# Transformer block: retention and forgetting attention, gated merge, SwiGLU feed-forward

A Trainium2 kernel in Tile, and a series of changes to it. Each change is traced through the code, then its result is given.

The kernel normalises the input, projects it, runs a retention branch and a forgetting-attention branch, merges both through sigmoid gates, and finishes with a gated feed-forward layer. Most matmul operands are split into a high and a low `F32R` part by ScalarE and VectorE, and `three` accumulates three matmuls per product in one PSUM bank. In the attention section `chain` lists 32 steps, eight per head pair: `fox_scores` makes one score tile, `fox_turn` turns it `LAG` steps later, and `fox_values` multiplies a whole pair by the values, while `fill` slips projection and gate matmuls in between. While `pinned[0]` is true, `in_order` holds TensorE's instructions to the order of the code. Tile orders all other reads and writes, and a tile that reuses a slot is written only when every access to the earlier tile is done.

## The kernel

This version passes the check below. Parts that the changes do not touch are left out, as marked.

~~~python
from contextlib import ExitStack
import numpy as np
import concourse.bass as bass
import concourse.tile as tile
from concourse import mybir
from concourse._compat import with_exitstack
F32 = mybir.dt.float32
F32R = mybir.dt.float32r
I32 = mybir.dt.int32
BF16 = mybir.dt.bfloat16
AF = mybir.ActivationFunctionType
ALU = mybir.AluOpType
AX = mybir.AxisListType
P = 128
D = 1024
S = 512
NT = S // P
NK = D // P
RH, RDK, RDV = 4, 64, 128
FH, FD = 8, 64
DFF = 2816
NF = DFF // P
EPS = 1e-6
MM3 = 3 / 2400.0
WARM = 8 * (512,) + 3 * (128,)
NEG = -1e30
PAD_CST, PAD_FTOK, PAD_SM = 104, 104, 32
C_GMIX = 0
C_GFFN = C_GMIX + NK
C_BF = C_GFFN + NK
C_GQ = C_BF + FH
C_GK = C_GQ + 1
C_ZETA = C_GK + 1
C_GCH = C_ZETA + RH
C_EARLY = C_GCH + 2
T_ID = 0
T_TRI = T_ID + P
T_MASK = T_TRI + P
C_TAB = T_MASK + P
C_COS = 0
C_SIN = C_COS + NT * 2 * 32
C_DEC = C_SIN + NT * 2 * 32
C_GRET = C_DEC + RH * P
C_XI = C_GRET + RH * RDV
C_LATE = C_XI + 2 * P
@with_exitstack
def block_kernel(ctx: ExitStack, tc, x, xT, c_early, c_tab, c_late, w_qf, w_tok, w_vg, w_a, w_y, w_o, w_gu, w_gl, w_dn, w_dh, out):
    nc = tc.nc
    PS = bass.MemoryType.PSUM
    tt, ts, stt = nc.vector.tensor_tensor, nc.vector.tensor_scalar, nc.vector.scalar_tensor_tensor
    act = nc.scalar.activation
    pinned = [False, None]
    def after(ins, prev):
        tc.add_manual_dep(ins.ins, prev.ins.name, mybir.DependencyInfo(mybir.DependencyClass.NoSync, mybir.DependencyReason.DATA), reason="order")
    def in_order(ins):
        if pinned[0]:
            if pinned[1] is not None:
                after(ins, pinned[1])
            pinned[1] = ins
    def mm(o, **kw):
        in_order(nc.tensor.matmul(o, **kw))
    def turn(o, src):
        in_order(nc.tensor.transpose(out=o, in_=src, identity=ident))
    def f32(ap):
        return ap.bitcast(F32)
    cst = tc.alloc_tile_pool(name="cst", bufs=1, side="left")
    wp = tc.alloc_tile_pool(name="wp", bufs=1, side="left")
    ftok = tc.alloc_tile_pool(name="ftok", bufs=1, side="left")
    rtok = tc.alloc_tile_pool(name="rtok", bufs=1, side="left")
    drp = tc.alloc_tile_pool(name="drp", bufs=1, space=bass.MemoryType.DRAM)
    rwk = tc.alloc_tile_pool(name="rwk", bufs=2, side="left")
    sm = ctx.enter_context(tc.tile_pool(name="sm", bufs=2, side="right"))
    hp = tc.alloc_tile_pool(name="hp", bufs=1, side="right")
    bp = tc.alloc_tile_pool(name="bp", bufs=1, side="right")
    ps = tc.alloc_tile_pool(name="ps", bufs=2, space=PS)
    def bank(tag):
        return ps.tile([P, 512], F32, name=tag, tag=tag, bufs={"acc": 4, "sc": 2, "tp": 2}[tag])
    ce = cst.tile([P, C_EARLY], F32, name="ce")
    ss1 = cst.tile([P, NT], F32, name="ss1")
    rstd1 = cst.tile([P, NT], F32, name="rstd1")
    ones = cst.tile([P, P], F32, name="ones")
    gq = cst.tile([P, 1], F32, name="gq")
    r1 = cst.tile([P, S], F32, name="r1")
    cst.tile([P, PAD_CST], F32, name="pad")
    sm.tile([P, PAD_SM], F32, name="pad", tag="pad", bufs=1)
    warm = rwk.tile([P, 512], BF16, name="warm")
    nc.vector.memset(warm, 0.0)
    cold = sm.tile([P, 2], F32, name="cold", tag="cold", bufs=1)
    nc.gpsimd.memset(cold, 0.0)
    ctab = cst.tile([P, C_TAB], F32, name="ctab")
    ident, tri, mask = (ctab[:, o:o + P] for o in (T_ID, T_TRI, T_MASK))
    def rsqrt(dst, ss, inv_n, shape, nm, pool=None, behind=None):
        v = (pool or sm).tile(shape, F32, name=nm + "v", tag=nm + "v", bufs=1 if pool else 2)
        yi = (pool or sm).tile(shape, I32, name=nm + "y", tag=nm + "y", bufs=1 if pool else 2)
        a = (pool or sm).tile(shape, F32, name=nm + "a", tag=nm + "a", bufs=1 if pool else 2)
        y = yi.bitcast(F32)
        first = ts(out=v, in0=ss, scalar1=inv_n, scalar2=EPS, op0=ALU.mult, op1=ALU.add)
        if behind is not None:
            after(first, behind)
        ts(out=yi, in0=v.bitcast(I32), scalar1=1, scalar2=None, op0=ALU.logical_shift_right)
        ts(out=yi, in0=yi, scalar1=-1.0, scalar2=float(0x5F3759DF), op0=ALU.mult, op1=ALU.add)
        for i in range(3):
            stt(out=a, in0=y, scalar=-0.5, in1=y, op0=ALU.mult, op1=ALU.mult)
            tt(out=a, in0=a, in1=v, op=ALU.mult)
            last = stt(out=dst if i == 2 else y, in0=a, scalar=1.5, in1=y, op0=ALU.add, op1=ALU.mult)
        return last
    for n in WARM:
        mm(bank("tp")[:, :n], lhsT=warm[:, 0:P], rhs=warm[:, :n], start=True, stop=True)
    WU, WP = 1056, 1152
    RAW, WB, SG, PT, CBUF = 2, 3, 14, 2, 2
    RF, CF, PF, SF, LAG = (5.72, 4.64, 5.6, 4.6, 11.2), (3.0, 2.0, 2.26, 4.0), 5.9, (0.63, 0.83, 1.57, 1.4), 3
    VF = 1.8
    raw_pools, part_pools, turns = [wp] * RAW, [wp] * WB, [0, 0]
    def next_pool(pools, n):
        pool = pools[turns[n] % len(pools)]
        turns[n] += 1
        return pool, pools.count(pool)
    def load_w(src, width=1024):
        pool, bufs = next_pool(raw_pools, 0)
        raw = pool.tile([P, WU if pool is wp else 1024], F32, name="raw", tag="raw", bufs=bufs)
        load_w.last = nc.sync.dma_start(out=raw[:, :width], in_=src)
        return raw
    def split_raw(raw, width=1024):
        pool, bufs = next_pool(part_pools, 1)
        h = pool.tile([P, WP if pool is wp else 1024], F32R, name="wh", tag="wh", bufs=bufs)
        l = pool.tile([P, WP if pool is wp else 1024], F32R, name="wl", tag="wl", bufs=bufs)
        split_raw.last = (nc.scalar.copy(out=h[:, :width], in_=raw[:, :width]),
                          tt(out=l[:, :width], in0=raw[:, :width], in1=f32(h)[:, :width], op=ALU.subtract))
        return h, l
    def split_w(src, width=1024):
        h, l = split_raw(begun.pop(0) if begun else load_w(src, width), width)
        if coming:
            begun.append(load_w(*coming.pop(0)))
        return h, l
    begun, coming = [], []
    def gmix(k):
        return ce[:, C_GMIX + k:C_GMIX + k + 1]
    def gffn(k):
        return ce[:, C_GFFN + k:C_GFFN + k + 1]
    def three(o, sh, sl, mh, ml, first, last):
        mm(o, lhsT=sh, rhs=mh, start=first, stop=False)
        mm(o, lhsT=sh, rhs=ml, start=False, stop=False)
        mm(o, lhsT=sl, rhs=mh, start=False, stop=last)
    def split_ps(src, h, l):
        nc.scalar.copy(out=h, in_=src)
        tt(out=l, in0=src, in1=f32(h), op=ALU.subtract)
    xh = hp.tile([P, NK, S], F32R, name="xh")
    xl = hp.tile([P, NK, S], F32R, name="xl")
    xf = [rtok.tile([P, 4, S], F32, name="xf", tag=f"rtok{i}") for i in range(2)]
    xs = [ftok.tile([P, 2, D], F32, name="xs", tag=n) for n in ("qf", "kf")]
    raws = [wp.tile([P, WU], F32, name="raw", tag="raw", bufs=RAW) for u in range(2)]
    spare = ftok.tile([P, 2, 1024], F32, name="spare", tag="vf")
    raws += [spare[:, u, :] for u in range(2)]
    first_units = [[wp.tile([P, WP], F32R, name=n, tag=n, bufs=WB) for n in ("wh", "wl")] for u in range(4)]
    for k in range(NK):
        u, cs = k // 2, slice(k % 2 * 512, k % 2 * 512 + 512)
        raw, xk, (h, l) = raws[u][:, cs], xf[k // 4][:, k % 4, :], first_units[u]
        load = nc.sync.dma_start(out=xk, in_=xT[:, k, :])
        if k == 0:
            nc.scalar.dma_start(out=ce, in_=c_early)
            nc.scalar.copy(out=cold[:, 0:1], in_=cold[:, 1:2])
        loads = (load, nc.sync.dma_start(out=raw, in_=w_tok[2, u, :, cs]))
        if k == 2:
            for load in loads:
                tc.add_manual_dep(load.ins, head.ins.name, mybir.DependencyInfo(mybir.DependencyClass.Sync, mybir.DependencyReason.DATA), reason="the first two pairs of tiles come alone")
# ... lines 166 to 186 left out
    blocks = [bp.tile([P, 2, 1024], F32, name=f"blk{b}") for b in range(4)]
    def load_block(b):
        for v in range(2):
            nc.sync.dma_start(out=blocks[b][:, v, :], in_=w_vg[b, v])
# ... lines 191 to 200 left out
    cl = rtok.tile([P, C_LATE], F32, name="cl")
# ... lines 202 to 205 left out
    def broadcast_cols(r, dst, wide=None, behind=None):
# ... lines 207 to 211 left out
        for t in range(NT):
            if wide is None:
                rb = sm.tile([P, P], F32, name="rb", tag="rb")
                ts(out=rb, in0=ones, scalar1=r[:, t:t + 1], scalar2=None, op0=ALU.mult)
            turn(pb[:, t * P:(t + 1) * P], rb if wide is None else wide[:, t, :])
        nc.scalar.copy(out=dst, in_=pb)
    def tok_group(src, evac, cuts=(512,), done=(), behind=None):
        u = 0
        for c, w in enumerate(cuts):
# ... lines 221 to 235 left out
    def run(gen):
        for _ in gen:
            pass
    class Fill:
        def __init__(self, *gens):
            self.gens, self.debt = list(gens), 0.0
        def step(self):
            while self.gens:
                c = next(self.gens[0], None)
                if c is not None:
                    return c
                self.gens.pop(0)
            return None
# ... lines 249 to 256 left out
        def until(self, left):
            while len(self.gens) > left:
                self.step()
    def evac_to(dst, func):
        def f(t, c, acc):
            act(out=dst[:, t, :], in_=acc, func=func, scale=rstd1[:, t:t + 1])
        return f
    rz = rtok.tile([P, NT, 512], F32, name="rz", tag="rz")
    def unit(group):
        return lambda u, width: w_tok[group, u]
    B12, B11, B21, B22 = blocks
    xv = [f.rearrange("p (j o) t -> p j o t", o=2) for f in xf]
    HS = S // 2
    A11, A12, A21, A22 = ((0, 0), (1, 0), (0, HS), (1, HS))
    sums = ftok.tile([P, 2, 4, HS], F32, name="sums", tag="vf")
    def x_sum(n, p, q, op, behind=None):
# ... lines 273 to 278 left out
        h = bp.tile([P, 4, HS], F32R, name="sh", tag="sh", bufs=2)
        l = bp.tile([P, 4, HS], F32R, name="sl", tag="sl", bufs=2)
        split_to_parts(sums[:, n], h, l)
        return lambda j, tp: tuple(f[:, j, tp * P:(tp + 1) * P] for f in (h, l))
    def split_to_parts(src, h, l):
        nc.scalar.copy(out=h, in_=src)
        tt(out=l, in0=src, in1=f32(h), op=ALU.subtract)
    def x_block(b):
        return lambda j, tp: tuple(f[:, 2 * j + b[0], b[1] + tp * P:b[1] + (tp + 1) * P] for f in (xh, xl))
# ... lines 288 to 296 left out
    def products(os, parts, stat, new, by_bank=False):
        steps = [(j, tp) for j in range(4) for tp in range(2)]
        for j, tp in sorted(steps, key=lambda s: s[1]) if by_bank else steps:
            h, l = parts[j // 2]
            cs = slice(j % 2 * 512, j % 2 * 512 + 512)
            sh, sl = stat(j, tp)
            for n, (a, b) in enumerate(((sh, h), (sl, h), (sh, l))):
                mm(os[tp], lhsT=a, rhs=b[:, cs], start=new and j + n == 0, stop=j == 3 and n == 2, skip_group_check=not new)
    def squares(t, behind):
        junk = ftok.tile([P, D], BF16, name="junk", tag="sq", bufs=1)
        one = act(out=junk, in_=xs[t // 2][:, t % 2, :], func=AF.Square, accum_out=ss1[:, t:t + 1])
        after(one, behind)
        return one
    def add_to(block, v, other, behind=None):
        one = tt(out=block[:, v, :], in0=block[:, v, :], in1=other[:, v, :], op=ALU.add)
        if behind is not None:
            after(one, behind)
# ... lines 314 to 328 left out
    us = [ftok.tile([P, 4, 512], F32, name="u", tag=n) for n in ("qf", "kf")]
# ... lines 330 to 333 left out
    turn_of = [t1_low]
    def queue(ins):
        after(ins, turn_of[0])
        turn_of[0] = ins
        return ins
    def half(block, v):
        parts = split_raw(block[:, v, :])
        queue(split_raw.last[1])
        return parts
    def sum_half(block, v, other):
        queue(tt(out=block[:, v, :], in0=block[:, v, :], in1=other[:, v, :], op=ALU.add))
    def x_parts(n, p, q, op):
        for i in range(2):
            to = sums[:, n, 2 * i:2 * i + 2, :]
            p_, q_ = (to if b is None else xv[i][:, :, b[0], b[1]:b[1] + HS] for b in (p, q))
            queue(tt(out=to, in0=p_, in1=q_, op=op))
    def x_low(n):
        h = bp.tile([P, 4, HS], F32R, name="sh", tag="sh", bufs=2)
        l = bp.tile([P, 4, HS], F32R, name="sl", tag="sl", bufs=2)
        nc.scalar.copy(out=h, in_=sums[:, n])
        queue(tt(out=l, in0=sums[:, n], in1=f32(h), op=ALU.subtract))
        return lambda j, tp: tuple(f[:, j, tp * P:(tp + 1) * P] for f in (h, l))
# ... lines 356 to 385 left out
    wide = ftok.tile([P, NT, P], F32, name="wide", tag="sq", bufs=1)
    vr = rtok.tile([P, NT, 512], F32, name="vr", tag="rtok0")
    gs = rtok.tile([P, NT, 512], F32, name="gs", tag="rtok1")
# ... lines 389 to 396 left out
    turn_act = [split_raw.last[0]]
    def act_queue(ins):
        after(ins, turn_act[0])
        turn_act[0] = ins
    def scaled(o, bank_, t):
        act_queue(act(out=o, in_=bank_, func=AF.Copy, scale=rstd1[:, t:t + 1]))
    def gate_of(t):
        act_queue(act(out=gs[:, t, :], in_=gs[:, t, :], func=AF.Silu, scale=rstd1[:, t:t + 1]))
# ... lines 405 to 418 left out
    orp = tc.alloc_tile_pool(name="orp", bufs=1, side="right")
    sgp = tc.alloc_tile_pool(name="sgp", bufs=1, side="right")
    orh = orp.tile([P, RH, S], F32R, name="orh")
    orl = orp.tile([P, RH, S], F32R, name="orl")
# ... lines 423 to 430 left out
    def ret_rotate(t):
# ... lines 432 to 435 left out
        rot = rwk.tile([P, 512], F32, name="rot", tag="rot")
        r5 = rot.rearrange("p (a h s d) -> p a h s d", a=2, h=RH, s=2)
        ta = rwk.tile([P, 2, RH, 32], F32, name="ta", tag="ta", bufs=1)
        tb = rwk.tile([P, 2, RH, 32], F32, name="tb", tag="tb", bufs=1)
        first = gp.tensor_tensor(out=ta, in0=z1, in1=c, op=ALU.mult)
        if t == 0:
            tc.add_manual_dep(first.ins, last_low.ins.name, mybir.DependencyInfo(mybir.DependencyClass.Sync, mybir.DependencyReason.DATA), reason="GpSimd's part comes behind most of the sums")
        gp.tensor_tensor(out=tb, in0=z2, in1=s, op=ALU.mult)
        gp.tensor_tensor(out=r5[:, :, :, 0, :], in0=ta, in1=tb, op=ALU.subtract)
        td = rwk.tile([P, 2, RH, 32], F32, name="td", tag="ta", bufs=1)
        tcc = rwk.tile([P, 2, RH, 32], F32, name="tcc", tag="tb", bufs=1)
# ... lines 447 to 449 left out
        kz = rwk.tile([P, 256], F32, name="kz", tag="kz")
# ... lines 451 to 453 left out
    def ret_turn(t):
        rot = ret[t]["rot"]
        rT = rwk.tile([P, 6, P], F32, name="rT", tag="rT")
# ... lines 457 to 462 left out
    def ret_scores(t):
        rT, kz = ret[t]["rT"], ret[t]["kz"]
        sT = rwk.tile([P, 512], F32, name="sT", tag="sT")
# ... lines 466 to 472 left out
        if t < NT - 1:
# ... lines 474 to 477 left out
            sn = rwk.tile([P, 2, P], F32, name="sn", tag="sn")
# ... lines 479 to 497 left out
    def ret_norm(t):
        o = ret[t]["o"]
        o = [o[h % 2][:, (h // 2) * P:(h // 2 + 1) * P] for h in range(RH)]
        mv = sm.tile([P, RH, 2], F32, name="mv", tag="mv")
        bs = sm.tile([P, RH, 6], F32, name="bs", tag="bs")
        r4 = sm.tile([P, RH], F32, name="r4", tag="r4")
# ... lines 504 to 509 left out
        og = rwk.tile([P, 512], F32, name="og", tag="og")
        for h in range(RH):
            hs = slice(h * P, (h + 1) * P)
            ts(out=og[:, hs], in0=o[h], scalar1=mv[:, h, 0:1], scalar2=r4[:, h:h + 1], op0=ALU.subtract, op1=ALU.mult)
        ret[t].update(og=og)
    def ret_out(t):
        og = ret[t]["og"]
        after(gp.tensor_tensor(out=gs[:, t, :], in0=gs[:, t, :], in1=gret, op=ALU.mult), ret[1]["rotated"])
        tt(out=og, in0=og, in1=gs[:, t, :], op=ALU.mult)
        pt = bank("tp")
        for h in range(RH):
            turn(pt[:, h * P:(h + 1) * P], og[:, h * P:(h + 1) * P])
        tq = slice(t * P, (t + 1) * P)
        split_ps(pt.rearrange("p (h q) -> p h q", h=RH), orh[:, :, tq], orl[:, :, tq])
    vf = ftok.tile([P, NT, FH * FD], F32, name="vf", tag="vf")
    qf = ftok.tile([P, NT, FH * FD], F32, name="qf", tag="qf")
    kf = ftok.tile([P, NT, FH * FD], F32, name="kf", tag="kf")
    fz = ftok.tile([P, NT, FH], F32, name="fz")
    def head_norm(z):
        s8 = sm.tile([P, NT, FH], F32, name="s8", tag="s8")
        def one(t):
            sq = ftok.tile([P, 512], F32, name="sq", tag="sq", bufs=1)
            act(out=sq, in_=z[:, t, :], func=AF.Square)
            nc.vector.tensor_reduce(out=s8[:, t, :], in_=sq.rearrange("p (h d) -> p h d", h=FH), axis=AX.X, op=ALU.add)
            if t == NT - 1:
                r8 = sm.tile([P, NT, FH], F32, name="r8", tag="r8")
                rsqrt(r8.rearrange("p t h -> p (t h)"), s8.rearrange("p t h -> p (t h)"), 1.0 / FD, [P, NT * FH], "n8")
                for u in range(NT):
                    z3 = z[:, u, :].rearrange("p (h d) -> p h d", h=FH)
                    gp.tensor_tensor(out=z3, in0=z3, in1=r8[:, u, :].rearrange("p (h o) -> p h o", o=1).broadcast_to([P, FH, FD]), op=ALU.mult)
                normed.append(z)
        return one
    normed = []
    qnorm, knorm = head_norm(qf), head_norm(kf)
    def evac_qf(t, c, acc):
        sc = rstd1[:, t:t + 1]
        act(out=qf[:, t, c * 256:c * 256 + 256], in_=acc[:, 0:256], func=AF.Copy, scale=sc)
        if c:
            fox["fz"] = stt(out=fz[:, t, :], in0=acc[:, 256:264], scalar=sc, in1=ce[:, C_BF:C_BF + FH], op0=ALU.mult, op1=ALU.add)
            qnorm(t)
    def evac_kf(t, c, acc):
        act(out=kf[:, t, :], in_=acc, func=AF.Copy, scale=rstd1[:, t:t + 1])
        knorm(t)
    def fox_bias(h):
        cb = fwk.tile([P, S], F32, name="cb", tag="cb", bufs=CBUF)
        nc.sync.dma_start(out=cb, in_=cd[h:h + 1, :].broadcast_to([P, S]))
        return cb
    ra, rb = slice(0, FD), slice(FD, P)
    def turn_heads(z, ts_=range(NT)):
        if 0 in ts_:
            turn_heads.sq = rtok.tile([P, 4, 4, NT, 32], F32, name="zsq", tag="rz")
        for t in ts_:
            nc.vector.transpose(out=turn_heads.sq.rearrange("p b a t j -> p a b t j")[:, :, :, t, :], in_=z[:, t, :].rearrange("p (a b j) -> p a b j", a=4, b=4))
    def put_heads(z, sq, name):
        zd = drp.tile([4, 32, 4, 512], F32, name="zd", tag="zd" + name)
        zt = z.rearrange("p t f -> p (t f)").rearrange("p (u c j) -> p u c j", c=4, j=32)
        for c in range(4):
            put = nc.sync.dma_start(out=zd[:, :, c, :].rearrange("b j x -> j b x"), in_=sq[32 * c:32 * c + 32].rearrange("p b a t j -> p b (a t j)"))
            after(put, load_w.last)
        for c in range(4):
            nc.sync.dma_start(out=zt[:, :, c, :], in_=zd[:, :, c, :].rearrange("b j (u i) -> (b j) u i", i=32))
    def turn_q():
        if normed and "rotated" in ret[NT - 1]:
            if "q" not in fox:
                turn_heads(qf)
            elif fox["q"] == 2:
                put_heads(qf, turn_heads.sq, "q")
            fox["q"] = fox.get("q", 0) + 1
    def fox_prep(a, e, part):
        r, o = ((ra, rb), (rb, ra))[e]
        z, g = ((kf, gk), (qf, gq))[part]
        zr, gr = z[r, a, :], g[r]
        h = fwk.tile([P, S], F32R, name=("tk", "tq")[part], tag=f"{('tk', 'tq')[part]}{e}", bufs=1)
        act(out=h[r], in_=zr, func=AF.Copy, scale=gr)
        if part == 0:
            nc.sync.dma_start(out=f32(h)[o], in_=f32(h)[r])
        to = h[o] if part else kls[e][r]
        stt(out=to, in0=zr, scalar=gr, in1=f32(h)[r], op0=ALU.mult, op1=ALU.subtract)
        fox[("k", "q")[part], e] = h
    def fox_scores(a, e, i):
        tq, tk, kl = fox["q", e], fox["k", e], kls[e]
        if i == NT - 1:
            fox["cb"] = fox_bias(2 * a + e)
            fox["pT", a, e] = fwk.tile([P, 3 * 384 + S], F32, name="pT", tag="pT", bufs=PT)
        cb = fox["cb"]
        n = (i + 1) * P
        m = max(n, 256)
        qs = slice(i * P, n)
        gp.tensor_tensor(out=cb[:, qs], in0=cb[:, qs], in1=mask, op=ALU.add)
        sc = bank("sc")
        mm(sc[:, :m], lhsT=tq[:, qs], rhs=tk[:, :m], start=True, stop=False)
        mm(sc[:, :m], lhsT=tq[:, qs], rhs=kl[:, :m], start=False, stop=True)
        pr = fwk.tile([P, n], F32, name="pr", tag=f"pr{i}", bufs=1)
        nm = sm.tile([P, 1], F32, name="nm", tag="nm", bufs=4)
        rs = sm.tile([P, 1], F32, name="rs", tag="rs", bufs=4)
        ri = sm.tile([P, 1], F32, name="ri", tag="ri", bufs=4)
        nc.vector.tensor_tensor_reduce(out=pr[:, :n], in0=cb[:, :n], in1=sc[:, :n], scale=-1.0, scalar=3e38,
                                       op0=ALU.add, op1=ALU.min, accum_out=nm)
        fox["last"] = act(out=pr[:, :n], in_=pr[:, :n], func=AF.Exp, scale=-1.0, bias=nm, accum_out=rs)
        nc.vector.reciprocal(out=ri, in_=rs)
        ts(out=pr[:, :n], in0=pr[:, :n], scalar1=ri, scalar2=None, op0=ALU.mult)
        fox["pr", a, e, i] = pr
    def fox_turn(a, e, i):
        pr, pT = fox["pr", a, e, i], fox["pT", a, e]
        pt = bank("tp")
        for j in range(i + 1):
            turn(pt[:, j * P:(j + 1) * P], pr[:, j * P:(j + 1) * P])
        row = pT[:, i * P:(i + 1) * P]
        dst = bass.AP(tensor=row.tensor, offset=row.offset, ap=[row.ap[0], [384, i + 1], [1, P]])
        src = pt[:, :(i + 1) * P].rearrange("p (j q) -> p j q", j=i + 1)
        if i == 3:
            nc.vector.tensor_copy(out=dst, in_=src)
        else:
            nc.scalar.copy(out=dst, in_=src)
    def fox_values(a):
        av = bank("sc")
        for j in range(NT):
            for e in range(2):
                mm(av[e * FD:(e + 1) * FD, j * P:], lhsT=vf[:, j, (2 * a + e) * FD:(2 * a + e + 1) * FD],
                   rhs=fox["pT", a, e][:, j * 512:j * 384 + 512], start=j == 0, stop=j == NT - 1)
        split_ps(av, ofh[:, a, :], ofl[:, a, :])
    def feat(src, nu, mh, ml, evac):
        accs = [bank("acc") for _ in range(2)]
        for k in range(4 * nu):
            if k % 4 == 0:
                h, l = split_w(src(k // 4))
            for m2 in range(2):
                fs = slice(k % 4 * 256 + m2 * P, k % 4 * 256 + m2 * P + P)
                three(accs[m2], h[:, fs], l[:, fs], mh[:, k, :], ml[:, k, :], k == 0, k == 4 * nu - 1)
                if k == 4 * nu - 1:
                    evac(m2, accs[m2])
                yield S * MM3
    sig = {}
    def gates(mp, which=(0, 1)):
        for g in which:
            def evac(m2, acc):
                sg = sgp.tile([P, S], F32, name="sg", tag="sg", bufs=SG)
                tt(out=sg, in0=acc, in1=r1, op=ALU.mult)
                sig[g, 2 * mp + m2] = sg
            yield from feat(lambda u: w_a[g, mp, u], 2, xh, xl, evac)
    pinned[0] = True
    fill = Fill(tok_group(lambda u, width: w_qf[u, :, :width], evac_qf, (256, 264), (queue_q,), turn_act[0]),
                tok_group(unit(1), evac_kf), tok_group(unit(0), evac_to(vf, AF.Copy)), gates(0), gates(1), gates(2), gates(3, (0,)))
    coming += [(w_qf[u, :, :w * 4], w * 4) for u, w in ((1, 256), (2, 264), (3, 264))] + [(w_tok[g, u], 1024) for g in (1, 0) for u in range(4)]
    begun += [load_w(*coming.pop(0)) for _ in range(2)]
    ret_rotate(0)
    fill(RF[0])
    broadcast_cols(rstd1, r1, wide, turn_of[0])
    ret_turn(0)
    ret_rotate(1)
    fill(RF[1])
    ret_scores(0)
    for t in range(NT):
        fill(RF[2])
        if t + 1 < NT:
            ret_turn(t + 1)
            if t + 2 < NT:
                ret_rotate(t + 2)
        if t:
            fill(RF[3])
            ret_out(t - 1)
        turn_q()
        fill(RF[3])
        turn_q()
        ret_values(t)
        if t + 1 < NT:
            ret_scores(t + 1)
        ret_norm(t)
    fill(RF[4])
    ret_out(NT - 1)
    turn_q()
    turn_heads(kf, range(2))
    fill.until(5)
    turn_q()
    turn_heads(kf, range(2, NT))
    fzf = fz.rearrange("p t h -> p (t h)")
    fa = ftok.tile([P, NT * FH], F32, name="fa")
    lf = ftok.tile([P, NT, FH], F32, name="lf")
    lff = lf.rearrange("p t h -> p (t h)")
    stt(out=fa, in0=fzf, scalar=-1.0, in1=fzf, op0=ALU.mult, op1=ALU.max)
    act(out=fa, in_=fa, func=AF.Exp, scale=-1.0)
    act(out=fa, in_=fa, func=AF.Ln, bias=1.0)
    stt(out=lff, in0=fzf, scalar=0.0, in1=fa, op0=ALU.min, op1=ALU.subtract)
    lp = ftok.tile([P, NT - 1, FH], F32, name="lp")
    nc.vector.tensor_copy(out=lp[:, 0, :], in_=lf[:, 0, :])
    for j in range(1, NT - 1):
        tt(out=lp[:, j, :], in0=lp[:, j - 1, :], in1=lf[:, j, :], op=ALU.add)
    fill(CF[0])
    cps = bank("tp")
    mm(cps[:, :NT * FH], lhsT=tri, rhs=lff, start=True, stop=False)
    mm(cps[:, FH:NT * FH], lhsT=ones, rhs=lp.rearrange("p t h -> p (t h)"), start=False, stop=True)
    cs = ftok.tile([P, NT, FH], F32, name="cs")
    ftok.tile([P, PAD_FTOK], F32, name="pad")
    nc.vector.tensor_copy(out=cs, in_=cps[:, 0:NT * FH].rearrange("p (t h) -> p t h", t=NT))
    put_heads(kf, turn_heads.sq, "k")
    rwk.release()
    rtok.release()
    fill(CF[1])
    pc = bank("tp")
    for t in range(NT):
        turn(pc[0:FH, t * P:(t + 1) * P], cs[:, t, :])
    cT = ftok.tile([FH, S], F32, name="cT", tag="sq", bufs=1)
    nc.vector.tensor_scalar_mul(cT, pc[0:FH, :], -1.0)
    cd = drp.tile([FH, S], F32, name="cd")
    nc.sync.dma_start(out=cd, in_=cT)
    fwk = tc.alloc_tile_pool(name="fwk", bufs=2, side="left")
    ofp = tc.alloc_tile_pool(name="ofp", bufs=1, side="right")
    kls = [fwk.tile([P, S], F32R, name="kl", tag=f"kl{e}", bufs=1) for e in range(2)]
    for e, o in enumerate((rb, ra)):
        gp.memset(f32(kls[e])[o], 0.0)
    fill(CF[2])
    for part in range(2):
        fox_prep(0, 0, part)
    fill(CF[3])
    fill(PF)
    ofh = ofp.tile([P, 4, S], F32R, name="ofh")
    ofl = ofp.tile([P, 4, S], F32R, name="ofl")
    chain = [(a, e, i) for a in range(4) for e in range(2) for i in reversed(range(NT))]
    for s in range(len(chain) + LAG + 2):
        if s < len(chain) and s % 8 < 2:
            fox_prep(s // 8, 1, s % 8)
        if s % 8 in (4, 5) and s // 8 < 3:
            fox_prep(s // 8 + 1, 0, s % 8 - 4)
        if s < len(chain):
            fox_scores(*chain[s])
        v = s - LAG - 1
        if v >= 0 and v % 8 == 7:
            fill(VF + 2.0 * (v == len(chain) - 1))
            if v == 7:
                fill.until(4)
            fox_values(v // 8)
        if LAG <= s < len(chain) + LAG:
            fox_turn(*chain[s - LAG])
        fill(SF[chain[s][2]] if s < len(chain) else SF[0] + 0.8)
    fill.until(3)
    pinned[0] = False
    fwk.release()
    ftok.release()
    mgp = tc.alloc_tile_pool(name="mgp", bufs=1, side="left")
    mgh = mgp.tile([P, NK, S], F32R, name="mgh")
    mgl = mgp.tile([P, NK, S], F32R, name="mgl")
    for mp in range(4):
        if mp > 0:
            fill.until(3 - mp)
            if mp == 3:
                run(gates(mp, (1,)))
        ys = []
        for g, (yh, yl) in enumerate(((orh, orl), (ofh, ofl))):
            run(feat(lambda u: w_y[g, mp], 1, yh, yl, lambda m2, acc: ys.append(acc)))
        for m2 in range(2):
            m = 2 * mp + m2
            s0, s1 = sig[0, m], sig[1, m]
            for sg in (s0, s1):
                after(act(out=sg, in_=sg, func=AF.Sigmoid), fox["last"])
            tt(out=s0, in0=ys[m2], in1=s0, op=ALU.mult)
            tt(out=s1, in0=ys[2 + m2], in1=s1, op=ALU.mult)
            tt(out=s0, in0=s0, in1=s1, op=ALU.add)
            nc.scalar.copy(out=mgh[:, m, :], in_=s0)
            tt(out=mgl[:, m, :], in0=s0, in1=f32(mgh)[:, m, :], op=ALU.subtract)
    ofp.release()
# ... lines 770 to 772 left out
    HT = S // 2
    xp = tc.alloc_tile_pool(name="xp", bufs=1, side="right")
    x1 = xp.tile([P, NK, S], F32, name="x1")
    xfh = [xp.tile([P, 7, HT], F32R, name="xfh", tag=f"xfh{j}") for j in range(4)]
    xfl = [xp.tile([P, 7, HT], F32R, name="xfl", tag=f"xfl{j}") for j in range(4)]
    s4 = xp.tile([P, 4, HT], F32, name="s4", tag="s4")
    wq = tc.alloc_tile_pool(name="wq", bufs=1, side="right")
    tmp = tc.alloc_tile_pool(name="tmp", bufs=1, side="left")
# ... lines 781 to 783 left out
    for i in range(4):
        nc.sync.dma_start(out=x1[:, 2 * i:2 * i + 2, :], in_=xT[:, 2 * i:2 * i + 2, :])
    def split_x(j, at, f):
        cast = nc.scalar.copy(out=xfh[j][:, at, :], in_=f)
        tt(out=xfl[j][:, at, :], in0=f, in1=f32(xfh[j])[:, at, :], op=ALU.subtract)
        return cast
    def x_sums(j):
        fx = tmp.tile([P, 7, HT], F32, name="fx", tag="fx")
        for m2 in range(2):
            act(out=fx[:, 2 * m2:2 * m2 + 2, :], in_=x1[:, 2 * j + m2, :].rearrange("p (s t) -> p s t", s=2), func=AF.Copy, scale=gffn(2 * j + m2))
        tt(out=fx[:, S1, :], in0=fx[:, A21, :], in1=fx[:, A22, :], op=ALU.subtract)
        tt(out=fx[:, S2, :], in0=fx[:, S1, :], in1=fx[:, A11, :], op=ALU.subtract)
# ... lines 796 to 798 left out
    for mp in range(4):
        def evac_o(m2, acc):
# ... lines 801 to 808 left out
            else:
                sq2 = tmp.tile([P, S], F32, name="sq2", tag="sq2")
# ... lines 811 to 816 left out
    GROUPS = [512] * 5 + [256]
    ring, fq = [0], None
    def pair_tile(pool, dt, name, tag):
        return pool.tile([P, 2, 1024], dt, name=name, tag=tag)
    def load_group(g, which):
        w = GROUPS[g]
        for b in which:
            block = pair_tile(fq if b == B21 and g % 2 else wq, F32, f"b{b}", "b2f" if b == B21 and g % 2 else f"b{b}")
            raws[g][b] = [block[:, v, :2 * w] for v in range(2)]
            for v in range(2):
                nc.sync.dma_start(out=raws[g][b][v], in_=w_gu[g, b, v] if w == 512 else w_gl[b, v])
    def ring_parts():
        i = ring[0] % 3
        ring[0] += 1
        hl = pair_tile(fq if i == 2 else wq, F32R, "ps", f"r{i}")
        return [hl[:, v, :] for v in range(2)]
# ... lines 833 to 842 left out
    def sum_of(g, b, c, v):
        queue(tt(out=raws[g][b][v], in0=raws[g][b][v], in1=raws[g][c][v], op=ALU.add))
        return raws[g][b][v]
    def sums_in_parts(g, b, c):
        return [part(f) for f in [sum_of(g, b, c, v) for v in range(2)]]
# ... lines 848 to 855 left out
    HALF = 8
    parts_of = {}
    def h_tile(k):
        return pf[:, :, k, :]
    def prepare(k):
# ... lines 861 to 870 left out
        if n % 4 == 2:
            prepare.hl = wq.tile([P, 4, S], F32R, name="hl", tag="b2")
        hl = (xp.tile([P, 2, S], F32R, name="hl", tag="s4") if n % 4 == 0 else fq.tile([P, 2, S], F32R, name="hl", tag="b2f") if n % 4 == 1
# ... lines 874 to 880 left out
    def p_sums(j):
        fx = wq.tile([P, 4, HT], F32, name="fx", tag="b1")
# ... lines 883 to 900 left out
    fq = tc.alloc_tile_pool(name="fq", bufs=1, side="left")
    fq.tile([P, 64], F32, name="pad")
# ... lines 903 to 906 left out
    def put_h(g, cs):
        for c in cs:
            pb = bank("tp")
            for t in range(NT):
                turn(pb[:, t * P:(t + 1) * P], hs[g][t][:, c * P:(c + 1) * P])
            nc.scalar.copy(out=h_tile(4 * g + c), in_=pb.rearrange("p (s t) -> p s t", s=2))
    SQUARES = range(5)
    def turn_squares(g, t, pinned_=True):
        to = squares[g, t // 2].rearrange("p b c t j -> p c b t j")[:, :, :, t % 2, :]
        turned = nc.vector.transpose(out=to, in_=hs[g][t].rearrange("p (c b j) -> p c b j", c=4, b=4))
        return queue(turned) if pinned_ else turned
    def place_of_squares(g, half):
        squares[g, half] = xp.tile([P, 4, 4, 2, 32], F32, name="squares", tag="s4")
    def put_squares(g, half, which=range(16)):
        for i in which:
            a, b = i // 4, i % 4
            to = pf[32 * b:32 * b + 32, half, 4 * g:4 * g + 4, :].rearrange("p c (t a j) -> p (c t) a j", t=2, a=4)
            nc.sync.dma_start(out=to[:, :, a, :], in_=squares[g, half][32 * a:32 * a + 32, b].rearrange("p c t j -> p (c t) j"))
    squares = {}
    us_all = [fq.tile([P, 4, 512], F32, name=f"us{tp}", tag=f"us{tp}") for tp in range(2)]
    pinned[0] = True
    for g, w in enumerate(GROUPS):
        def u_(tp, slot):
            if w == 512:
                return us_all[tp][:, slot, :]
            return us_all[tp][:, 1 + slot // 2 * 2, slot % 2 * w:slot % 2 * w + w]
        x_, z_, y_ = [bank("acc") for _ in range(2)], [bank("acc") for _ in range(2)], [bank("sc") for _ in range(2)]
        def keep(slot, os, behind=None):
            for tp in range(2):
                copy = nc.scalar.copy(out=u_(tp, slot), in_=os[tp][:, :w])
                if behind:
                    after(copy, behind)
        if g == 0:
# ... lines 940 to 945 left out
            fp = tc.alloc_tile_pool(name="fp", bufs=1, side="left")
            pf = fp.tile([P, 2, NF, HT], F32, name="pf")
# ... lines 948 to 971 left out
        def gate_0():
            for tp in range(2):
                queue(tt(out=u_(tp, 0), in0=y_[tp][:, :w], in1=u_(tp, 0), op=ALU.add))
                act(out=u_(tp, 0), in_=u_(tp, 0), func=AF.Silu, scale=rstd2[:, tp:tp + 1])
# ... lines 976 to 1030 left out
    def whole(k, ms):
        h, l, ph, pl = parts_of[k]
        for m in ms:
            fs = slice(m * P, (m + 1) * P)
            three(accs[m], h[:, fs], l[:, fs], ph, pl, k == HALF, k == NF - 1)
            if k == NF - 1:
                tt(out=x1[:, m, :], in0=accs[m], in1=x1[:, m, :], op=ALU.add)
# ... lines 1038 to 1043 left out
    for k in range(HALF + 2, NF):
        prepare(k)
        if k - HALF - 2 in (0, 2):
            half = (k - HALF - 2) // 2
            name = ("xfh", "xfl")[half]
            squares[SQUARES[-1], half] = xp.tile([P, 7, HT], F32, name="squares", tag=name + "3")[:, 0:4, :].rearrange("p b (c t j) -> p b c t j", c=4, t=2)
            for t in range(2):
                after(turn_squares(SQUARES[-1], 2 * half + t, False), prepare.low)
        if k - HALF - 2 in (0, 4):
# ... lines 1053 to 1055 left out
            (xfh, xfl)[half][3] = xp.tile([P, 7, HT], F32R, name=name, tag=name + "3")
# ... lines 1057 to 1059 left out
    WT = {"raw": (4, F32, (fq, "us0"), (wq, "b3")), "ah": (3, F32R, (wq, "b1"), (fq, "b2f")), "al": (3, F32R, (fq, "r2"), (wq, "r1")), "t": (4, F32, (wq, "b0")),
          "c0": (4, F32R, (wq, "r0")), "c1": (4, F32R, (wq, "b2"))}
    seen = {}
    def wtile(name):
        n, dt, *places = WT[name]
        i = seen.get(name, 0)
        seen[name] = i + 1
        pool, tag = places[i % len(places)]
        return pool.tile([P, n, 512], dt, name=name, tag=tag)
    def split_to(src, tags):
        if len(tags) == 1:
            hl = wtile(tags[0])
# ... lines 1072 to 1075 left out
        return h, l
    def factors(src, behind=None):
        raw, t = wtile("raw"), wtile("t")
        t13, t24 = t[:, 0:2, :], t[:, 2:4, :]
# ... lines 1080 to 1091 left out
    def product(o, w, slot, new, js=range(4)):
        (h, l), i = w
        for j in js:
            fs = slice(j * P, (j + 1) * P)
            for n, (st, mv) in enumerate(((h, xfh), (h, xfl), (l, xfh))):
                first = new and j == 0 and n == 0
                mm(o, lhsT=st[:, i, fs], rhs=mv[j][:, slot, :], start=first, stop=j == 3 and n == 2, skip_group_check=not new)
# ... lines 1099 to 1116 left out
    def quarters(q, y, z, u):
        tt(out=q[:, 0, :], in0=y, in1=u[:, 0, :], op=ALU.add)
        tt(out=q[:, 2, :], in0=z, in1=u[:, 1, :], op=ALU.subtract)
        tt(out=q[:, 3, :], in0=u[:, 3, :], in1=u[:, 2, :], op=ALU.subtract)
    u2 = fq.tile([P, 2, 4, HT], F32, name="u2", tag="us1")
    def u_tile():
        turns_u[0] += 1
        return u2[:, turns_u[0] % 2]
    turns_u = [0]
    ws = [factors(w_dh[0])]
    for g in range(4):
# ... lines 1128 to 1139 left out
        u = u_tile()
        def put(i):
            nc.sync.dma_start(out=rows[i // 2][:, i % 2 * HT:i % 2 * HT + HT], in_=o[:, i, :])
        product(x, w["B11"], A11, True)
# ... lines 1144 to 1168 left out
def _constants():
# ... lines 1170 to 1176 left out
    def rope(a):
        a = a.astype(f).reshape(NT, P, half).transpose(1, 0, 2)
        return np.stack([a, a * f(RDK ** -0.5)], 2).reshape(P, NT * 2 * half)
    diff = idx[None, :] - idx[:, None]
    dec = [np.where(diff >= 0, ex(np.maximum(diff, 0) * lg[h]), 0).astype(f) for h in range(RH)]
    xi = np.stack([np.concatenate([np.tile(ex((idx + f(1)) * lg[2 * a + e]), (RDK, 1)) for e in range(2)]) for a in range(2)], 1).reshape(P, 2 * P)
# ... lines 1183 to 1191 left out
_CONST = _constants()
_OUTS = [((D, S), "float32")]
def _layout(i):
    a = {k: np.asarray(v) for k, v in i.items()}
    f = np.float32
    early = np.concatenate([
        a["g_mix"][0].reshape(NK, P).T, a["g_ffn"][0].reshape(NK, P).T,
        np.broadcast_to(a["b_forget"][0], (P, FH)),
        np.tile(a["g_fox_q"][0], 2)[:, None], np.tile(a["g_fox_k"][0], 2)[:, None], _CONST["zeta"], _CONST["gch"]], 1)
    tab = np.concatenate([_CONST["ident"], _CONST["tri"], _CONST["mask"]], 1)
    late = np.concatenate([_CONST["cos"], _CONST["sin"], _CONST["dec"], np.broadcast_to(a["g_ret_norm"][0], (P, RH * RDV)), _CONST["xi"]], 1)
    w = a["w_in"][0]
    def tok(m):
        return m.reshape(4, 2, P, m.shape[1]).transpose(0, 2, 1, 3).reshape(4, P, -1)
    def fm(m):
        k, n = m.shape
        return m.reshape(k // 512, 4, P, n // 256, 256).transpose(3, 0, 2, 1, 4).reshape(n // 256, k // 512, P, 1024)
    def halves(m):
        k, n = m.shape
        v = m.reshape(k // 256, 2, P, n // 256, 2, P)
        v = np.stack([v[:, 0, :, :, 1], v[:, 0, :, :, 0], v[:, 1, :, :, 0], v[:, 1, :, :, 1]])
        return v.transpose(3, 2, 0, 1, 4).reshape(n // 256, P, 4, k // 2)
    def pair_blocks(a0, a1):
        v = np.stack([m.reshape(2, 2, 2, P, -1)[:, :, o] for o, m in ((0, a1), (0, a0), (1, a0), (1, a1))])
        return v.transpose(0, 1, 3, 2, 4).reshape(4, 2, P, -1)
    qf = np.zeros((4, P, 4 * 264), f)
    for u in range(4):
        c = w[u % 2 * 512:u % 2 * 512 + 512, 1536 + u // 2 * 256:1792 + u // 2 * 256]
        if u // 2:
            c = np.concatenate([c, w[u % 2 * 512:u % 2 * 512 + 512, 3072:3080]], 1)
        qf[u, :, :4 * c.shape[1]] = c.reshape(4, P, -1).transpose(1, 0, 2).reshape(P, -1)
    r = {
        "x": a["x"][0], "xT": a["x"][0].T.reshape(NK, P, S).transpose(1, 0, 2),
        "c_early": early, "c_tab": tab, "c_late": late,
        "w_qf": qf,
        "w_tok": np.stack([tok(w[:, c:c + 512]) for c in (2560, 2048, 0)]),
        "w_vg": pair_blocks(w[:, 512:1024], w[:, 1024:1536]),
        "w_a": np.stack([fm(w[:, 3080:4104]), fm(w[:, 4104:5128])]),
        "w_y": np.stack([fm(a["w_ret_o"][0])[:, 0], fm(a["w_fox_o"][0])[:, 0]]),
        "w_o": fm(a["w_out"][0]),
        "w_gu": np.stack([pair_blocks(*(a[n][0][:, c:c + 512] for n in ("w_gate", "w_up"))) for c in range(0, 2560, 512)]),
        "w_gl": pair_blocks(*(a[n][0][:, 2560:] for n in ("w_gate", "w_up"))),
        "w_dn": a["w_down"][0][1024:].reshape(NF - 8, P, 2, D // 2),
        "w_dh": halves(a["w_down"][0][:1024]),
    }
    return {k: np.ascontiguousarray(v) for k, v in r.items()}
def kernel(**inputs):
    import concourse.bacc as _bacc
    from concourse.bass_utils import run_bass_kernel_spmd as _run
    nc = _bacc.Bacc("TRN2", target_bir_lowering=False, num_devices=1)
    arrays, args = {}, []
    for name, v in _layout(inputs).items():
        arrays[f"in_{name}_dram"] = v
        args.append(nc.dram_tensor(f"in_{name}_dram", v.shape, mybir.dt.from_np(v.dtype), kind="ExternalInput").ap())
    for i, (shape, dtype) in enumerate(_OUTS):
        args.append(nc.dram_tensor(f"out_{i}_dram", shape, mybir.dt.from_np(np.dtype(dtype)), kind="ExternalOutput").ap())
    with tile.TileContext(nc) as tc:
        block_kernel(tc, *args)
    r = _run(nc, [arrays], core_ids=[0])
    return r.results[0]["out_0_dram"].T.reshape(1, S, D)
~~~

## The check

Each version is built for the chip and then run in the instruction-level simulator with its race detector on. The run must end, and the outputs must be finite and agree with the reference within bounds. A version can fail by a data race (a PSUM bank conflict among them), a semaphore race, a deadlock, NaN or inf, wrong values, a read of memory that it has not written, or a refusal by the build. The simulator fills memory that was never written with NaN and refuses most reads of bytes that still belong to an earlier tile. Tile gives a tile its slot at its first write; tiles of one tag take their slots in the order in which the code first writes them, while other ready work may be reordered; a deadlock over slots is found when the kernel is built.

## Change 1, to the kernel above

~~~diff
--- before.py
+++ after.py
@@ -107,9 +107,9 @@
     for n in WARM:
         mm(bank("tp")[:, :n], lhsT=warm[:, 0:P], rhs=warm[:, :n], start=True, stop=True)
     WU, WP = 1056, 1152
-    RAW, WB, SG, PT, CBUF = 2, 3, 14, 2, 2
-    RF, CF, PF, SF, LAG = (5.72, 4.64, 5.6, 4.6, 11.2), (3.0, 2.0, 2.26, 4.0), 5.9, (0.63, 0.83, 1.57, 1.4), 3
-    VF = 1.8
+    RAW, WB, SG, PT, CBUF = 2, 3, 14, 3, 2
+    RF, CF, PF, SF, LAG = (5.72, 4.64, 5.6, 4.6, 11.2), (3.0, 2.0, 2.26, 4.0), 5.9, (0.63, 0.83, 1.57, 1.4), 2
+    VF, VLAG = 1.8, 7
     raw_pools, part_pools, turns = [wp] * RAW, [wp] * WB, [0, 0]
     def next_pool(pools, n):
         pool = pools[turns[n] % len(pools)]
~~~

The change raises `PT` from 2 to 3, lowers `LAG` from 3 to 2, and adds a name `VLAG` that the printed code does not read. Two things are to be checked: whether the pool `fwk`, with a third `pT` slot, fits in SBUF beside the other open pools, and whether every `fox_turn` of a pair is issued before the `fox_values` that reads its `pT`.

`fwk` holds two `kl`, four `tk`/`tq` and two `cb` tiles of 2048 bytes each, `pr0` to `pr3` with 5120 bytes together, and now three `pT` of (3 * 384 + 512) * 4 = 6656 bytes. That is 41472 bytes, or 40.5 KiB, and 56.5 KiB with the 16 KiB of `ofp`. Both are opened after `rwk.release()` and `rtok.release()`. The printed tiles of `rwk` come to 26 KiB and those of `rtok` to 31 KiB, and both pools stood while `orp` and `sgp` were already open. The 57 KiB given back cover the 56.5 KiB.

Pair `a` is scored at steps 8a to 8a + 7, so with `LAG` 2 its last `fox_turn` is issued at 8a + 9. `v = s - LAG - 1` reaches `v % 8 == 7` at 8a + 10, one step later. The loop's 36 steps include 33 and 34 for the last pair.

Each single `pr{i}` slot is rewritten four steps after its scores, two steps after `fox_turn` read it. The next pair's first `pT` write comes at 8a + 10, behind `fox_values` in that step.

Verdict: it passes the check.

Result: the version passed the check.

## Change 2, on top of change 1

~~~diff
--- before.py
+++ after.py
@@ -555,6 +555,7 @@
         nc.sync.dma_start(out=cb, in_=cd[h:h + 1, :].broadcast_to([P, S]))
         return cb
     ra, rb = slice(0, FD), slice(FD, P)
+    TRI, PSQ = (0, 3, 5, 6), 2
     def turn_heads(z, ts_=range(NT)):
         if 0 in ts_:
             turn_heads.sq = rtok.tile([P, 4, 4, NT, 32], F32, name="zsq", tag="rz")
@@ -590,44 +591,58 @@
         tq, tk, kl = fox["q", e], fox["k", e], kls[e]
         if i == NT - 1:
             fox["cb"] = fox_bias(2 * a + e)
-            fox["pT", a, e] = fwk.tile([P, 3 * 384 + S], F32, name="pT", tag="pT", bufs=PT)
+            if e == 0:
+                fox["rs"] = sm.tile([P, 2, NT], F32, name="rs", tag="rs", bufs=2)
         cb = fox["cb"]
         n = (i + 1) * P
         m = max(n, 256)
         qs = slice(i * P, n)
         gp.tensor_tensor(out=cb[:, qs], in0=cb[:, qs], in1=mask, op=ALU.add)
-        sc = bank("sc")
+        sc = bank(("sc", "tp")[i % 2])
         mm(sc[:, :m], lhsT=tq[:, qs], rhs=tk[:, :m], start=True, stop=False)
         mm(sc[:, :m], lhsT=tq[:, qs], rhs=kl[:, :m], start=False, stop=True)
         pr = fwk.tile([P, n], F32, name="pr", tag=f"pr{i}", bufs=1)
         nm = sm.tile([P, 1], F32, name="nm", tag="nm", bufs=4)
-        rs = sm.tile([P, 1], F32, name="rs", tag="rs", bufs=4)
-        ri = sm.tile([P, 1], F32, name="ri", tag="ri", bufs=4)
         nc.vector.tensor_tensor_reduce(out=pr[:, :n], in0=cb[:, :n], in1=sc[:, :n], scale=-1.0, scalar=3e38,
                                        op0=ALU.add, op1=ALU.min, accum_out=nm)
-        fox["last"] = act(out=pr[:, :n], in_=pr[:, :n], func=AF.Exp, scale=-1.0, bias=nm, accum_out=rs)
-        nc.vector.reciprocal(out=ri, in_=rs)
-        ts(out=pr[:, :n], in0=pr[:, :n], scalar1=ri, scalar2=None, op0=ALU.mult)
+        fox["last"] = act(out=pr[:, :n], in_=pr[:, :n], func=AF.Exp, scale=-1.0, bias=nm, accum_out=fox["rs"][:, e, i:i + 1])
         fox["pr", a, e, i] = pr
     def fox_turn(a, e, i):
-        pr, pT = fox["pr", a, e, i], fox["pT", a, e]
-        pt = bank("tp")
-        for j in range(i + 1):
-            turn(pt[:, j * P:(j + 1) * P], pr[:, j * P:(j + 1) * P])
-        row = pT[:, i * P:(i + 1) * P]
-        dst = bass.AP(tensor=row.tensor, offset=row.offset, ap=[row.ap[0], [384, i + 1], [1, P]])
-        src = pt[:, :(i + 1) * P].rearrange("p (j q) -> p j q", j=i + 1)
-        if i == 3:
-            nc.vector.tensor_copy(out=dst, in_=src)
-        else:
-            nc.scalar.copy(out=dst, in_=src)
+        if i == NT - 1:
+            fox["sq"] = fwk.tile([P, 4, 10, 32], F32, name="psq", tag="psq", bufs=PSQ)
+        pr, to = fox["pr", a, e, i], fox["sq"].rearrange("p b c j -> p c b j")
+        squares_ = pr.rearrange("p (k b j) -> p k b j", b=4, j=32)
+        for k0, k1, step in ((0, min(i, 1), 3), (2, i, 1)):
+            if k1 >= k0:
+                c = TRI[k0] + i
+                nc.vector.transpose(out=to[:, c:c + (k1 - k0) * step + 1:step], in_=squares_[:, k0:k1 + 1])
+    def fox_put(a, e):
+        pd = drp.tile([4, 32, 4, 320], F32, name="pd", tag=f"pd{e}")
+        put = nc.sync.dma_start(out=pd.rearrange("g m b x -> (g m) (b x)"), in_=fox["sq"].rearrange("p b c j -> p (b c j)"))
+        after(put, load_w.last)
+        pT = fox["pT", a, e] = fwk.tile([P, 4, 320], F32, name="pT", tag="pT", bufs=PT)
+        for b in range(4):
+            nc.sync.dma_start(out=pT[32 * b:32 * b + 32], in_=pd[:, :, b, :].rearrange("g m x -> m g x"))
+        if e:
+            ri = sm.tile([P, 2, NT], F32, name="ri", tag="ri", bufs=2)
+            nc.vector.reciprocal(out=ri, in_=fox["rs"])
+            rd = drp.tile([2, NT, P], F32, name="rd", tag="rd")
+            after(nc.sync.dma_start(out=rd.rearrange("e i p -> p e i"), in_=ri), load_w.last)
+            rw = fox["rw", a] = fwk.tile([P, S], F32, name="rw", tag="rw", bufs=1)
+            for h, rows in enumerate((ra, rb)):
+                nc.sync.dma_start(out=rw[rows], in_=rd[h:h + 1].rearrange("o i p -> o (i p)").broadcast_to([FD, S]))
     def fox_values(a):
         av = bank("sc")
-        for j in range(NT):
+        o = av.rearrange("p (g i j) -> p g i j", g=4, i=NT)
+        for k in range(NT):
+            c = TRI[k] + k
             for e in range(2):
-                mm(av[e * FD:(e + 1) * FD, j * P:], lhsT=vf[:, j, (2 * a + e) * FD:(2 * a + e + 1) * FD],
-                   rhs=fox["pT", a, e][:, j * 512:j * 384 + 512], start=j == 0, stop=j == NT - 1)
-        split_ps(av, ofh[:, a, :], ofl[:, a, :])
+                mm(o[e * FD:(e + 1) * FD, :, k:, :].rearrange("p g i j -> p g (i j)"), lhsT=vf[:, k, (2 * a + e) * FD:(2 * a + e + 1) * FD],
+                   rhs=fox["pT", a, e][:, :, 32 * c:32 * (c + NT - k)], start=k == 0, stop=k == NT - 1)
+        o = o.rearrange("p g i j -> p i g j")
+        tt(out=o, in0=o, in1=fox["rw", a].rearrange("p (i g j) -> p i g j", i=NT, g=4), op=ALU.mult)
+        h, l = (f[:, a, :].rearrange("p (i g j) -> p i g j", i=NT, g=4) for f in (ofh, ofl))
+        split_ps(o, h, l)
     def feat(src, nu, mh, ml, evac):
         accs = [bank("acc") for _ in range(2)]
         for k in range(4 * nu):
@@ -725,22 +740,26 @@
     ofh = ofp.tile([P, 4, S], F32R, name="ofh")
     ofl = ofp.tile([P, 4, S], F32R, name="ofl")
     chain = [(a, e, i) for a in range(4) for e in range(2) for i in reversed(range(NT))]
-    for s in range(len(chain) + LAG + 2):
+    for s in range(len(chain) + VLAG):
         if s < len(chain) and s % 8 < 2:
             fox_prep(s // 8, 1, s % 8)
         if s % 8 in (4, 5) and s // 8 < 3:
             fox_prep(s // 8 + 1, 0, s % 8 - 4)
         if s < len(chain):
             fox_scores(*chain[s])
-        v = s - LAG - 1
+        v = s - VLAG
         if v >= 0 and v % 8 == 7:
-            fill(VF + 2.0 * (v == len(chain) - 1))
+            fill(VF)
             if v == 7:
                 fill.until(4)
             fox_values(v // 8)
         if LAG <= s < len(chain) + LAG:
             fox_turn(*chain[s - LAG])
+            if s % 4 == (LAG + 3) % 4:
+                fox_put(*chain[s - LAG][:2])
         fill(SF[chain[s][2]] if s < len(chain) else SF[0] + 0.8)
+    fill(VF)
+    fox_values(3)
     fill.until(3)
     pinned[0] = False
     fwk.release()
@@ -1238,7 +1257,7 @@
 def kernel(**inputs):
     import concourse.bacc as _bacc
     from concourse.bass_utils import run_bass_kernel_spmd as _run
-    nc = _bacc.Bacc("TRN2", target_bir_lowering=False, num_devices=1)
+    nc = _bacc.Bacc("TRN2", target_bir_lowering=False, num_devices=1, dynamic_dma_scratch_size=1024)
     arrays, args = {}, []
     for name, v in _layout(inputs).items():
         arrays[f"in_{name}_dram"] = v
~~~

The change turns the unnormalised `pr` by `nc.vector.transpose` and a DRAM round trip, and scales by the reciprocal row sums in `fox_values`. Two things are to be checked: whether the strided matmuls into `av` cover and accumulate each column exactly as `TRI` lays out `pT`, and whether `fox["rs"]`, when `fox_put` reads it, is the tile holding that pair's sums.

`fox_turn` puts key block `k` of query block `i` at square `TRI[k] + i`: 0 to 3 for `k` = 0, 4 to 6 for 1, 7 and 8 for 2, 9 for 3. `fox_values` starts at `c = TRI[k] + k`, which is 0, 4, 7, 9, and takes `NT - k` squares, just those of `i` from `k` to 3. The output `o[..., k:, :]` names the same `i`; `k` = 0 starts all 512 columns, later ones add. Coverage holds, and the two `e` lie in different partition quadrants.

`fox["rs"]` is one key for all pairs. `fox_scores` replaces it when `e == 0` and `i == NT - 1`, at steps 0, 8, 16 and 24. `fox_put` runs where `s % 4 == 1`, so for pair 0 and `e` = 1 it runs at step 9.

By then step 8 has bound the key to pair 1's new tile. Only `[:, 0, 3]` from step 8 and `[:, 0, 2]` from step 9 have an `accum_out` before `nc.vector.reciprocal(out=ri, in_=fox["rs"])`. That instruction reads all eight columns, so six are read unwritten, and pair 0's own sums are lost.

Verdict: it reads memory that it has not written, or goes out of bounds.

Result: the version read memory that it had not written, or went out of bounds.

~~~text
RuntimeError: Attempt to read data for sbuf tensor rs_1992 (id: 283) accessed memory that's partially uninitialized
~~~

## Change 3, on top of change 1

~~~diff
--- before.py
+++ after.py
@@ -555,6 +555,7 @@
         nc.sync.dma_start(out=cb, in_=cd[h:h + 1, :].broadcast_to([P, S]))
         return cb
     ra, rb = slice(0, FD), slice(FD, P)
+    TRI, PSQ = (0, 3, 5, 6), 2
     def turn_heads(z, ts_=range(NT)):
         if 0 in ts_:
             turn_heads.sq = rtok.tile([P, 4, 4, NT, 32], F32, name="zsq", tag="rz")
@@ -590,44 +591,58 @@
         tq, tk, kl = fox["q", e], fox["k", e], kls[e]
         if i == NT - 1:
             fox["cb"] = fox_bias(2 * a + e)
-            fox["pT", a, e] = fwk.tile([P, 3 * 384 + S], F32, name="pT", tag="pT", bufs=PT)
+            if e == 0:
+                fox["rs", a] = sm.tile([P, 2, NT], F32, name="rs", tag="rs", bufs=2)
         cb = fox["cb"]
         n = (i + 1) * P
         m = max(n, 256)
         qs = slice(i * P, n)
         gp.tensor_tensor(out=cb[:, qs], in0=cb[:, qs], in1=mask, op=ALU.add)
-        sc = bank("sc")
+        sc = bank(("sc", "tp")[i % 2])
         mm(sc[:, :m], lhsT=tq[:, qs], rhs=tk[:, :m], start=True, stop=False)
         mm(sc[:, :m], lhsT=tq[:, qs], rhs=kl[:, :m], start=False, stop=True)
         pr = fwk.tile([P, n], F32, name="pr", tag=f"pr{i}", bufs=1)
         nm = sm.tile([P, 1], F32, name="nm", tag="nm", bufs=4)
-        rs = sm.tile([P, 1], F32, name="rs", tag="rs", bufs=4)
-        ri = sm.tile([P, 1], F32, name="ri", tag="ri", bufs=4)
         nc.vector.tensor_tensor_reduce(out=pr[:, :n], in0=cb[:, :n], in1=sc[:, :n], scale=-1.0, scalar=3e38,
                                        op0=ALU.add, op1=ALU.min, accum_out=nm)
-        fox["last"] = act(out=pr[:, :n], in_=pr[:, :n], func=AF.Exp, scale=-1.0, bias=nm, accum_out=rs)
-        nc.vector.reciprocal(out=ri, in_=rs)
-        ts(out=pr[:, :n], in0=pr[:, :n], scalar1=ri, scalar2=None, op0=ALU.mult)
+        fox["last"] = act(out=pr[:, :n], in_=pr[:, :n], func=AF.Exp, scale=-1.0, bias=nm, accum_out=fox["rs", a][:, e, i:i + 1])
         fox["pr", a, e, i] = pr
     def fox_turn(a, e, i):
-        pr, pT = fox["pr", a, e, i], fox["pT", a, e]
-        pt = bank("tp")
-        for j in range(i + 1):
-            turn(pt[:, j * P:(j + 1) * P], pr[:, j * P:(j + 1) * P])
-        row = pT[:, i * P:(i + 1) * P]
-        dst = bass.AP(tensor=row.tensor, offset=row.offset, ap=[row.ap[0], [384, i + 1], [1, P]])
-        src = pt[:, :(i + 1) * P].rearrange("p (j q) -> p j q", j=i + 1)
-        if i == 3:
-            nc.vector.tensor_copy(out=dst, in_=src)
-        else:
-            nc.scalar.copy(out=dst, in_=src)
+        if i == NT - 1:
+            fox["sq"] = fwk.tile([P, 4, 10, 32], F32, name="psq", tag="psq", bufs=PSQ)
+        pr, to = fox["pr", a, e, i], fox["sq"].rearrange("p b c j -> p c b j")
+        squares_ = pr.rearrange("p (k b j) -> p k b j", b=4, j=32)
+        for k0, k1, step in ((0, min(i, 1), 3), (2, i, 1)):
+            if k1 >= k0:
+                c = TRI[k0] + i
+                nc.vector.transpose(out=to[:, c:c + (k1 - k0) * step + 1:step], in_=squares_[:, k0:k1 + 1])
+    def fox_put(a, e):
+        pd = drp.tile([4, 32, 4, 320], F32, name="pd", tag=f"pd{e}")
+        put = nc.sync.dma_start(out=pd.rearrange("g m b x -> (g m) (b x)"), in_=fox["sq"].rearrange("p b c j -> p (b c j)"))
+        after(put, load_w.last)
+        pT = fox["pT", a, e] = fwk.tile([P, 4, 320], F32, name="pT", tag="pT", bufs=PT)
+        for b in range(4):
+            nc.sync.dma_start(out=pT[32 * b:32 * b + 32], in_=pd[:, :, b, :].rearrange("g m x -> m g x"))
+        if e:
+            ri = sm.tile([P, 2, NT], F32, name="ri", tag="ri", bufs=2)
+            nc.vector.reciprocal(out=ri, in_=fox["rs", a])
+            rd = drp.tile([2, NT, P], F32, name="rd", tag="rd")
+            after(nc.sync.dma_start(out=rd.rearrange("e i p -> p e i"), in_=ri), load_w.last)
+            rw = fox["rw", a] = fwk.tile([P, S], F32, name="rw", tag="rw", bufs=1)
+            for h, rows in enumerate((ra, rb)):
+                nc.sync.dma_start(out=rw[rows], in_=rd[h:h + 1].rearrange("o i p -> o (i p)").broadcast_to([FD, S]))
     def fox_values(a):
         av = bank("sc")
-        for j in range(NT):
+        o = av.rearrange("p (g i j) -> p g i j", g=4, i=NT)
+        for k in range(NT):
+            c = TRI[k] + k
             for e in range(2):
-                mm(av[e * FD:(e + 1) * FD, j * P:], lhsT=vf[:, j, (2 * a + e) * FD:(2 * a + e + 1) * FD],
-                   rhs=fox["pT", a, e][:, j * 512:j * 384 + 512], start=j == 0, stop=j == NT - 1)
-        split_ps(av, ofh[:, a, :], ofl[:, a, :])
+                mm(o[e * FD:(e + 1) * FD, :, k:, :].rearrange("p g i j -> p g (i j)"), lhsT=vf[:, k, (2 * a + e) * FD:(2 * a + e + 1) * FD],
+                   rhs=fox["pT", a, e][:, :, 32 * c:32 * (c + NT - k)], start=k == 0, stop=k == NT - 1)
+        o = o.rearrange("p g i j -> p i g j")
+        tt(out=o, in0=o, in1=fox["rw", a].rearrange("p (i g j) -> p i g j", i=NT, g=4), op=ALU.mult)
+        h, l = (f[:, a, :].rearrange("p (i g j) -> p i g j", i=NT, g=4) for f in (ofh, ofl))
+        split_ps(o, h, l)
     def feat(src, nu, mh, ml, evac):
         accs = [bank("acc") for _ in range(2)]
         for k in range(4 * nu):
@@ -725,22 +740,26 @@
     ofh = ofp.tile([P, 4, S], F32R, name="ofh")
     ofl = ofp.tile([P, 4, S], F32R, name="ofl")
     chain = [(a, e, i) for a in range(4) for e in range(2) for i in reversed(range(NT))]
-    for s in range(len(chain) + LAG + 2):
+    for s in range(len(chain) + VLAG):
         if s < len(chain) and s % 8 < 2:
             fox_prep(s // 8, 1, s % 8)
         if s % 8 in (4, 5) and s // 8 < 3:
             fox_prep(s // 8 + 1, 0, s % 8 - 4)
         if s < len(chain):
             fox_scores(*chain[s])
-        v = s - LAG - 1
+        v = s - VLAG
         if v >= 0 and v % 8 == 7:
-            fill(VF + 2.0 * (v == len(chain) - 1))
+            fill(VF)
             if v == 7:
                 fill.until(4)
             fox_values(v // 8)
         if LAG <= s < len(chain) + LAG:
             fox_turn(*chain[s - LAG])
+            if s % 4 == (LAG + 3) % 4:
+                fox_put(*chain[s - LAG][:2])
         fill(SF[chain[s][2]] if s < len(chain) else SF[0] + 0.8)
+    fill(VF)
+    fox_values(3)
     fill.until(3)
     pinned[0] = False
     fwk.release()
@@ -1238,7 +1257,7 @@
 def kernel(**inputs):
     import concourse.bacc as _bacc
     from concourse.bass_utils import run_bass_kernel_spmd as _run
-    nc = _bacc.Bacc("TRN2", target_bir_lowering=False, num_devices=1)
+    nc = _bacc.Bacc("TRN2", target_bir_lowering=False, num_devices=1, dynamic_dma_scratch_size=1024)
     arrays, args = {}, []
     for name, v in _layout(inputs).items():
         arrays[f"in_{name}_dram"] = v
~~~

The change turns `pr` through DRAM, keeps row sums per pair in `fox["rs", a]`, and normalises in `fox_values`, now `VLAG` steps behind the scores. Two things are to be checked: whether `fox["rs", a]` holds all eight sums of its pair when `fox_put` inverts it, and whether `pT` and `rw` still hold the right pair at every `fox_values` call, the one after the loop included.

`fox_scores` makes `fox["rs", a]` at step 8a, and `accum_out` fills one of its eight columns per step up to 8a + 7. `fox_put` runs where `s % 4 == 1`, so `e` = 1 of pair `a` is put at 8a + 9. Pair `a + 1` has its own key and the other of two slots; pair `a`'s slot is taken again at 8a + 16. The reciprocal reads eight written sums of its own pair.

`pT` is written at 8a + 5 and 8a + 9, and `v = s - VLAG` calls `fox_values(a)` at 8a + 14. Only the `pT` of step 8a + 13 comes between, in the third slot. The write that reuses the first slot, and the next `rw`, come at 8a + 17. For pair 3 the call comes at step 38 and again after the loop; no `fox_put` follows step 33, so the second call stores the same values.

`fwk` takes 48 KiB. With the printed tiles of `cst`, `wp`, `ftok`, `sm`, `hp`, `orp`, `sgp` and `ofp` that is about 210 KiB, within the 224 KiB of the Trainium skill's page "SBUF — State Buffer" less the 1024-byte scratch.

Verdict: it passes the check.

Result: the version passed the check.

## Change 4, on top of change 3

~~~diff
--- before.py
+++ after.py
@@ -740,7 +740,7 @@
     ofh = ofp.tile([P, 4, S], F32R, name="ofh")
     ofl = ofp.tile([P, 4, S], F32R, name="ofl")
     chain = [(a, e, i) for a in range(4) for e in range(2) for i in reversed(range(NT))]
-    for s in range(len(chain) + VLAG):
+    for s in range(len(chain) + LAG + 2):
         if s < len(chain) and s % 8 < 2:
             fox_prep(s // 8, 1, s % 8)
         if s % 8 in (4, 5) and s // 8 < 3:
~~~

The change ends the loop over `chain` at `len(chain) + LAG + 2` steps instead of `len(chain) + VLAG`. Two things are to be checked: whether the shorter loop still reaches every `fox_turn` and both `fox_put` calls of the last pair, and whether `fox_values` runs for all four pairs, so that `ofh` and `ofl` are fully written before they are read.

`len(chain) + LAG + 2` is 32 + 2 + 2 = 36, so `s` runs from 0 to 35. `fox_turn` is guarded by `LAG <= s < len(chain) + LAG`, steps 2 to 33, and step 33 turns `chain[31]`, the last entry. `fox_put` runs inside that guard where `s % 4 == 1`. Step 29 puts `chain[27]`, which is pair 3 with `e` = 0, and step 33 puts `chain[31]`, with `e` = 1 and `rw`. Both lie inside the loop.

`v = s - VLAG` meets `v % 8 == 7` at steps 14, 22, 30 and 38. The first three call `fox_values` for pairs 0, 1 and 2; step 38 is no longer reached. The line `fox_values(3)` behind the loop does pair 3, after the puts of steps 29 and 33, and no later tile takes its `pT` or `rw` slots.

The four calls write `[:, a, :]` of `ofh` and `ofl` for `a` from 0 to 3, all of their second dimension. They stand ahead of the `feat` calls that read both tiles. Whatever gate work is still in `fill.gens`, `fill.until(3)` sees to it that `gates(0)` is finished before the merge starts.

Verdict: it passes the check.

Result: the version passed the check.

## Change 5, on top of change 3

~~~diff
--- before.py
+++ after.py
@@ -598,7 +598,7 @@
         m = max(n, 256)
         qs = slice(i * P, n)
         gp.tensor_tensor(out=cb[:, qs], in0=cb[:, qs], in1=mask, op=ALU.add)
-        sc = bank(("sc", "tp")[i % 2])
+        sc = bank("sc")
         mm(sc[:, :m], lhsT=tq[:, qs], rhs=tk[:, :m], start=True, stop=False)
         mm(sc[:, :m], lhsT=tq[:, qs], rhs=kl[:, :m], start=False, stop=True)
         pr = fwk.tile([P, n], F32, name="pr", tag=f"pr{i}", bufs=1)
~~~

The change takes every score bank in `fox_scores` from the tag `sc`, where odd `i` used the tag `tp` before. Two things are to be checked: whether the two `sc` slots, shared with `av` in `fox_values`, are always released without a circular wait through the pinned matmul order, and whether each score bank is read in full before its slot's next tile is written.

Each of the 32 steps now takes one `sc` tile, and `fox_values(a)` adds `av` at step 8a + 14, behind that step's scores; both calls for pair 3 come behind the last scores. With two slots, a tile waits until a slot of its tag is free: the scores of 8a + 15 can wait for those of 8a + 14, and the scores of 8a + 16 for `av` or for the scores of 8a + 15. A score bank is released by `nc.vector.tensor_tensor_reduce` of its own step. `av` is released by the multiply with `rw` and by `split_ps`. `rw` was issued at 8a + 9 from sums finished at 8a + 7. Each release depends on matmuls that stand earlier in the pinned order, and none on the waiting scores. No circle closes.

The two score matmuls write `sc[:, :m]`, and the reduce reads `sc[:, :n]` with `n` at most `m`. For `i` = 0 the columns 128 to 255 are written and not needed. No other instruction reads a score bank. The next tile's first matmul waits for the release, which comes after the reduce, so its `start=True` touches the bank only when the old scores have moved to `pr`.

Verdict: it passes the check.

Result: the version passed the check.
